# A change to a kernel

A Trainium2 kernel in Tile. Each change is traced through the code before it is run; then its result is given, and at the end why.

## The inputs

From the reference program:

~~~python
D_MODEL = 1024
BATCH = 1
SEQ = 1024
DEPTH = 1
SSM_GROUP = 16
SSM_GROUPS = D_MODEL // 32
SSM_WIDTH = SSM_GROUP * SSM_GROUPS
SSM_STATE = 64
DT_MIN = 1e-3
DT_MAX = 1e-1
FOX_HEAD_DIM = 64
FOX_HEADS = D_MODEL // 128
FOX_WIDTH = FOX_HEADS * FOX_HEAD_DIM
Q_BLOCK = 128
MEM_LEN = 256
MEM_HEADS = 4
MEM_HEAD_DIM = 128
MEM_WIDTH = MEM_HEADS * MEM_HEAD_DIM
FFN_HIDDEN = -(-8 * D_MODEL // (3 * 256)) * 256
N_BRANCHES = 2
RMS_EPS = 1e-6
SPLIT_Q = SSM_WIDTH
SPLIT_K = SPLIT_Q + FOX_WIDTH
SPLIT_V = SPLIT_K + FOX_WIDTH
SPLIT_F = SPLIT_V + FOX_WIDTH
SPLIT_G = SPLIT_F + FOX_HEADS
IN_WIDTH = SPLIT_G + N_BRANCHES * D_MODEL
kernel_name = "hybrid_s5_fox_gated_block"
~~~

The reference program's inputs, by name, type and shape:

~~~text
x: float32 [1, 1024, 1024]
mem: float32 [1, 256, 1024]
norm_mix: float32 [1, 1024]
w_in: float32 [1, 1024, 4104]
b_forget: float32 [1, 8]
lam_re: float32 [1, 32, 64]
lam_im: float32 [1, 32, 64]
log_dt: float32 [1, 32]
b_re: float32 [1, 32, 64, 16]
b_im: float32 [1, 32, 64, 16]
c_re: float32 [1, 32, 16, 64]
c_im: float32 [1, 32, 16, 64]
d_skip: float32 [1, 512]
w_glu: float32 [1, 512, 2048]
w_fox_o: float32 [1, 512, 1024]
w_mix_out: float32 [1, 1024, 1024]
norm_mem_q: float32 [1, 1024]
norm_mem_kv: float32 [1, 1024]
w_mem_q: float32 [1, 1024, 512]
w_mem_kv: float32 [1, 1024, 1024]
w_mem_o: float32 [1, 512, 1024]
norm_ffn: float32 [1, 1024]
w_ffn_in: float32 [1, 1024, 5632]
w_ffn_out: float32 [1, 2816, 1024]
norm_final: float32 [1024]
~~~

## The kernel

This version passes the check below. Parts that the changes do not touch are left out, as marked.

~~~python
from collections import namedtuple
from contextlib import ExitStack
import concourse.bass as bass
import concourse.tile as tile
from concourse import mybir
from concourse.masks import make_identity
from concourse._compat import with_exitstack
F32 = mybir.dt.float32
F32R = mybir.dt.float32r
I32 = mybir.dt.int32
BF16 = mybir.dt.bfloat16
AF = mybir.ActivationFunctionType
ALU = mybir.AluOpType
AX = mybir.AxisListType
PSUM = bass.MemoryType.PSUM
DRAM = bass.MemoryType.DRAM
P = 128
D = 1024
L = 1024
NT = 8
GRP = 32
NH = 8
DH = 64
ML = 256
MH = 4
FH = 2816
EPS = 1e-6
SLOT = 1040
WSLOT = 1088
NEG = -1.0e30
GATE_POOL = True
POOL_LO = False
Y_AT = (0, 4, 5, 6, 8, 9, 11, 15)
ORDER_HEAD = ("""
R0 u R1 u h l P0 P1 P2 l R2 P3 h u l h R3 P4 P5 h u R4 R5 P6 u h l l u h R6 R7
P7 l P8 L u R8 P9 R9 h u R10 R11 h l u h P10 l P11 M u h l P12 h E0 l u P13 P14 l u
P15 E1 h l
""", """
h l P0 u R0 u R1 l P1 u h u R2 P2 P3 h h l l R3 R4 u R5 h l u P4 u R6 h l R7
R8 P5 R9 h l P6 u R10 P7 h R11 u u l M h u h l l E0 h l u h l
""", """
Q8 R0 u y1 h Q9 u u Q10 l Q11 R1 Q12 Q13 R2 h l y2 h u Q14 Q15 X R3 u y6 l h l GF0 R4 l
h u R5 u l R6 R7 h R8 R9 y7 h l u R10 R11 GA0 h l l h u h GS0 y5 h l u l y3 GR0 Gp01
h u u l M
""", """
l GF1 h u u h Gp02 u l GA1 h Gp06 l u Gp07 y4 Gp05 h GS1 h l l u Gp03 GF2 u GF3 h l u l Gp11
GR1 Gp12 Gp16 h u h l l Gp04 GA2 u u Gp17 Gp15 h h GS2 Gp21 l Gp22 Gp13 GR2 h l u u h l Gp14
""")
ORDER_IN = """
Fm Fn G D0 D1 D2 F0 F1 D3 F2 F3 X24 Qm Qn R-1 Tm0 Tm1 Tm2 Tm3 Em0 Em1 W0 Em2 Em3 X6 W1 K0 D4 W2 K1 Q0 M D5 W3 j0 Q1 R0 k0 F4 K2 Q2 j1 W4 k1 S0v K3 F5 Q3 R1 j2 S1v W5 k2 V0 D6 j3 S2v k3 V1 S3v F6 | F7 D7 L T00 E00 T01 E01 T02 E02 T03 E03 W6 Q4 Q5 R2
T04 E04 T05 E05 V2 D8 T06 E06 T07 E07 W7 V3 S4v S5v W8 v D9 U00 Q6 Q7 R3 S6v S7v W9 Da u00
T10 E10 T11 E11 U10 Wa T12 E12 T13 E13 Db u10 T14 E14 U20 Wb T15 E15 T16 E16 T17 E17 u20 U30 P0 u30 P1 U01 P2 u01 U11 u11 P3 U21 P4 u21 U31 P5 u31
"""
ORDER_GLU = """
g0 A3 F4 p26 x0 p27 S3 g2 v01 p25 p31 v00 R3 p23 F5 p24 s2 g3 x1 p32 x2
"""
ORDER_TAIL = """
w0 v20 s0 m0 a0 p36 A4 p37 S4 a1 p35 p33 v30 v31 p41 g4 F6 p42 v21 R4 s1 p34 W0 s3 p46 g1 m2 v11 p47 A5 p45 v10
m1 p51 S5 p52 m3 a3 b0 R5 a2 p43 p44 o00 o01 b1 p56 F7 A6 o10 s4 v40 o11 w1 W1 g5 v41 S6 p57 p55 R6 e01 p61 p53
p54 p62 e02 v50 e07 p66 g6 s5 m4 p67 b2 e05 o20 A7 p65 o21 e06 v51 p63 p71 S7 w2 e03 R7 p64 b3 o30 v61 m5 o31 p72 p76
w3 s6 b4 W2 v60 g7 p77 p75 W3 e04 p73 p74 o40 m6 o41 v71 b5 s7 v70 e11 m7 o50 M1 o51 b6 e12 o60 o61 e17 e21 b7 o70
e22 e27 o71
"""
EXTRA = (5, 8, 8, 10, 11, 11, 14, 15, 15, 17, 18, 18, 21, 22, 22, 24, 24, 25, 26, 27, 28, 29, 30, 31)
MAGIC = 12582912.0
RSQRT_BITS = 1597463007.0
INV_LN2 = 1.4426950408889634
LN2_HI = 0.693359375
LN2_LO = -2.12194440e-4
INV_2PI = 0.15915494309189535
TWO_PI_1 = 6.28125
TWO_PI_2 = 1.934051513671875e-3
TWO_PI_3 = 6.283185307179586 - TWO_PI_1 - TWO_PI_2
MULT = [*range(1, 9), *range(0, 128, 8), *range(0, 1024, 128)]
EXP_C = [1.0 / 5040, 1.0 / 720, 1.0 / 120, 1.0 / 24, 1.0 / 6, 0.5, 1.0]
SIN_C = [1.0 / 6227020800, -1.0 / 39916800, 1.0 / 362880, -1.0 / 5040, 1.0 / 120, -1.0 / 6]
COS_C = [1.0 / 479001600, -1.0 / 3628800, 1.0 / 40320, -1.0 / 720, 1.0 / 24, -0.5]
def f32(ap):
    return ap.bitcast(F32)
def by_step(row, h):
    return row.rearrange("p (t c) -> p t c", t=8)[:, :, 64 * h:64 * h + 64]
def columns_of(ps):
    return ps.rearrange("p (c t) -> p t c", t=8)
class Act:
    def __init__(self, pool, tag, bufs, nk, n, kg=2, name="a", lazy=False):
        self.kg, self.width = kg, D // kg
        def mk(s, k, h):
            return pool.tile([P, D], F32R, tag=tag, bufs=bufs, name=f"{name}{s}{k}_{h}") \
                .rearrange("p (k c) -> p k c", k=kg)
        def half(h):
            for k in range(nk // kg):
                for s, t in (("h", self.hi), ("l", self.lo)):
                    t[k][h] = mk(s, k, h)
        n_h = n // self.width
        self.hi, self.lo = [[[None] * n_h for _ in range(nk // kg)] for _ in range(2)]
        self.half = half
        if not lazy:
            for t, s in ((self.hi, "h"), (self.lo, "l")):
                for k in range(nk // kg):
                    for h in range(n_h):
                        t[k][h] = mk(s, k, h)
    def rhs(self, k, h):
        return tuple(t[k // self.kg][h][:, k % self.kg, :] for t in (self.hi, self.lo))
    def tok(self, k, t, nk=1):
        h, o = divmod(t * P, self.width)
        i = k % self.kg
        return tuple(a[k // self.kg][h][:, i:i + nk, o:o + P] if nk > 1 else a[k // self.kg][h][:, i, o:o + P]
                     for a in (self.hi, self.lo))
def weave(main, side, lead=0):
    n, m, done = len(main) - lead, len(side), 0
    for i, f in enumerate(main):
        f()
        want = m if i + 1 == len(main) else max(0, (i + 1 - lead) * m // max(n, 1))
        while done < want:
            side[done]()
            done += 1
class Shared:
    def __init__(self, pool):
        self.pool = pool
    def tmp(self, name, dt=F32):
        return self.pool.tile([P, D], dt, tag="tmp", bufs=6, name=name)
    def half(self, name, dt=F32):
        return self.pool.tile([P, 512], dt, tag="half", bufs=8, name=name)
class Block:
    BANKS = {"mm": 3, "sc": 2, "pv": 2, "misc": 1}
    def __init__(self, ctx, tc):
        self.tc, self.nc = tc, tc.nc
        nc = self.nc
        self.V, self.A, self.G, self.T, self.S = nc.vector, nc.scalar, nc.gpsimd, nc.tensor, nc.sync
        self.const = ctx.enter_context(tc.tile_pool(name="const", bufs=1))
        self.small = ctx.enter_context(tc.tile_pool(name="small", bufs=3))
        self.wpool = ctx.enter_context(tc.tile_pool(name="wpool", bufs=4))
        self.dram = ctx.enter_context(tc.tile_pool(name="dram", bufs=1, space=DRAM))
        self.psum = ctx.enter_context(tc.tile_pool(name="psum", bufs=2, space=PSUM))
        self.ident = self.const.tile([P, P], F32, name="ident")
        make_identity(nc, self.ident)
        self.mhalf = self.const.tile([P, 2], F32, name="mhalf")
        nc.vector.memset(self.mhalf, -0.5)
        self.junk = self.const.tile([P, 512], BF16, name="junk")
        self.nbank = 0
    def bank(self, tag=None):
        if tag is None:
            self.nbank = (self.nbank + 1) % 5
            tag = ("mm", "sc", "mm", "sc", "mm")[self.nbank]
        return self.psum.tile([P, 512], F32, tag=tag, bufs=self.BANKS[tag], name=tag)
    def wload(self, src, pool_lo=False):
        cols = src.shape[-1]
        raw = self.wpool.tile([P, SLOT], F32, tag="raw", bufs=2, name="raw")
        self.S.dma_start(raw[:, :cols], src)
        hi = self.wpool.tile([P, WSLOT], F32R, tag="whi", name="whi")
        lo = self.wpool.tile([P, WSLOT], F32R, tag="wlo", name="wlo")
        self.split(hi[:, :cols], lo[:, :cols], raw[:, :cols], pool_lo)
        return hi, lo
    def wblock(self, src, nk, pool_lo=False):
        n = src.shape[-1]
        return tuple(t[:, :n].rearrange("p (k c) -> p k c", k=nk) for t in self.wload(src, pool_lo))
    def mm3(self, ps, lh, ll, rh, rl, first, last):
        T = self.T
        T.matmul(ps, lh, rh, start=first, stop=False)
        T.matmul(ps, lh, rl, start=False, stop=False)
        T.matmul(ps, ll, rh, start=False, stop=last)
    def gemm_t(self, ps, wh, wl, act, h, nk, k0=0):
        for k in range(nk):
            rh, rl = act.rhs(k, h)
            self.mm3(ps, wh[:, k0 + k, :], wl[:, k0 + k, :], rh, rl, k == 0, k == nk - 1)
    def split(self, hi, lo, src, pool_lo=False):
        self.A.copy(hi, src)
        (self.G if pool_lo else self.V).tensor_sub(lo, src, f32(hi))
    def rstd(self, src):
        ss = self.small.tile([P, 2], F32, name="ss")
        for i in range(2):
            self.A.activation(self.junk, src[:, 512 * i:512 * i + 512], AF.Square, scale=1.0 / 32, accum_out=ss[:, i:i + 1])
        return self.rsqrt(ss, parts=2)
    def rsqrt(self, ms, parts=1):
        G, n = self.G, ms.shape[-1] // parts
        v, r, t = [self.small.tile([P, n], F32, name=f"{s}{n}") for s in ("ms", "r0", "rt")]
        if parts == 2:
            G.tensor_scalar(out=v, in0=ms[:, 0:1], scalar1=ms[:, 1:2], scalar2=EPS, op0=ALU.add, op1=ALU.add)
        else:
            G.tensor_scalar(out=v, in0=ms, scalar1=EPS, scalar2=None, op0=ALU.add)
        G.tensor_tensor(out=r, in0=v, in1=self.mhalf[:, 0:n], op=ALU.pow)
        G.tensor_tensor(out=t, in0=r, in1=r, op=ALU.mult)
        G.tensor_tensor(out=t, in0=t, in1=v, op=ALU.mult)
        G.tensor_scalar(out=t, in0=t, scalar1=-0.5, scalar2=1.5, op0=ALU.mult, op1=ALU.add)
        G.tensor_tensor(out=r, in0=t, in1=r, op=ALU.mult)
        return r
    def rsqrt_dve(self, a, b):
        V = self.V
        v, m, ri = [self.small.tile([P, 1], dt, name=s) for s, dt in (("fv", F32), ("fm", F32), ("fr", I32))]
        r = f32(ri)
        V.tensor_scalar(out=v, in0=a, scalar1=b, scalar2=None, op0=ALU.add)
        V.tensor_scalar(out=ri, in0=v.bitcast(I32), scalar1=-0.5, scalar2=RSQRT_BITS, op0=ALU.mult, op1=ALU.add)
        V.tensor_scalar(out=m, in0=v, scalar1=-0.5, scalar2=None, op0=ALU.mult)
        for _ in range(3):
            V.scalar_tensor_tensor(out=v, in0=m, scalar=r, in1=r, op0=ALU.mult, op1=ALU.mult)
            V.scalar_tensor_tensor(out=r, in0=v, scalar=1.5, in1=r, op0=ALU.add, op1=ALU.mult)
        return r
    def bcast_gain(self, pool, g):
        gb = pool.tile([P, D], F32, tag="gbc", bufs=1, name="gbc")
        self.S.dma_start(gb, g.partition_broadcast(P))
        return gb
    def norm_scale(self, xs, src, r, gb, pool=False):
        if pool:
            self.A.activation(xs, src, AF.Copy, scale=r)
            self.G.tensor_mul(xs, xs, gb)
        else:
            self.V.scalar_tensor_tensor(out=xs, in0=src, scalar=r, in1=gb, op0=ALU.mult, op1=ALU.mult)
    def turn(self, xs, b, bank):
        ps = self.bank(bank)
        for k in range(4):
            self.T.transpose(ps[:, k * P:(k + 1) * P], xs[:, (4 * b + k) * P:(4 * b + k + 1) * P], self.ident)
        return ps
    def turned(self, ps, b, act, t):
        for i in range(0, 4, act.kg):
            hi, lo = act.tok(4 * b + i, t, act.kg)
            self.split(hi, lo, ps[:, i * P:(i + act.kg) * P].rearrange("p (k c) -> p k c", k=act.kg))
    def norm_turn(self, xs, act, t):
        for b in range(2):
            self.turned(self.turn(xs, b, ("misc", "pv")[b]), b, act, t)
    def warm(self, n):
        ps = self.bank("misc")
        one = self.ident.bitcast(BF16)
        for _ in range(n):
            self.T.matmul(ps[:, :2 * P], one[:, :P], one, start=True, stop=True)
    def exp_parts(self, tile_, X):
        V = self.V
        xc, k, r, p = [tile_(s) for s in ("xc", "k", "r", "p")]
        V.tensor_scalar(out=xc, in0=X, scalar1=-87.0, scalar2=88.0, op0=ALU.max, op1=ALU.min)
        V.tensor_scalar(out=k, in0=xc, scalar1=INV_LN2, scalar2=MAGIC, op0=ALU.mult, op1=ALU.add)
        V.tensor_scalar(out=k, in0=k, scalar1=-MAGIC, scalar2=None, op0=ALU.add)
        V.scalar_tensor_tensor(out=r, in0=k, scalar=-LN2_HI, in1=xc, op0=ALU.mult, op1=ALU.add)
        V.scalar_tensor_tensor(out=r, in0=k, scalar=-LN2_LO, in1=r, op0=ALU.mult, op1=ALU.add)
        V.tensor_scalar(out=p, in0=r, scalar1=EXP_C[0], scalar2=None, op0=ALU.mult)
        for c in EXP_C[1:]:
            V.scalar_tensor_tensor(out=p, in0=p, scalar=c, in1=r, op0=ALU.add, op1=ALU.mult)
        ib = tile_("ib").bitcast(I32)
        V.tensor_scalar(out=ib, in0=k, scalar1=127.0, scalar2=8388608.0, op0=ALU.add, op1=ALU.mult)
        return p, f32(ib)
    def sincos(self, pool, tmp_pool, X, n, tag):
        V = self.V
        def tl(s):
            return (pool if s in ("sn", "cs") else tmp_pool).tile([P, n], F32, name=f"{tag}_{s}")
        k, h, h2, s, c = tl("k"), tl("h"), tl("h2"), tl("s"), tl("c")
        V.tensor_scalar(out=k, in0=X, scalar1=INV_2PI, scalar2=MAGIC, op0=ALU.mult, op1=ALU.add)
        V.tensor_scalar(out=k, in0=k, scalar1=-MAGIC, scalar2=None, op0=ALU.add)
        V.scalar_tensor_tensor(out=h, in0=k, scalar=-TWO_PI_1, in1=X, op0=ALU.mult, op1=ALU.add)
        V.scalar_tensor_tensor(out=h, in0=k, scalar=-TWO_PI_2, in1=h, op0=ALU.mult, op1=ALU.add)
        V.scalar_tensor_tensor(out=h, in0=k, scalar=-TWO_PI_3, in1=h, op0=ALU.mult, op1=ALU.add)
        V.tensor_scalar(out=h, in0=h, scalar1=0.5, scalar2=None, op0=ALU.mult)
        V.tensor_mul(h2, h, h)
        V.tensor_scalar(out=s, in0=h2, scalar1=SIN_C[0], scalar2=None, op0=ALU.mult)
        for a in SIN_C[1:]:
            V.scalar_tensor_tensor(out=s, in0=s, scalar=a, in1=h2, op0=ALU.add, op1=ALU.mult)
        V.scalar_tensor_tensor(out=s, in0=s, scalar=1.0, in1=h, op0=ALU.add, op1=ALU.mult)
        V.tensor_scalar(out=c, in0=h2, scalar1=COS_C[0], scalar2=None, op0=ALU.mult)
        for a in COS_C[1:]:
            V.scalar_tensor_tensor(out=c, in0=c, scalar=a, in1=h2, op0=ALU.add, op1=ALU.mult)
        sn, cs = tl("sn"), tl("cs")
        V.scalar_tensor_tensor(out=sn, in0=c, scalar=1.0, in1=s, op0=ALU.add, op1=ALU.mult)
        V.tensor_scalar(out=sn, in0=sn, scalar1=2.0, scalar2=None, op0=ALU.mult)
        V.tensor_mul(cs, s, s)
        V.tensor_scalar(out=cs, in0=cs, scalar1=-2.0, scalar2=1.0, op0=ALU.mult, op1=ALU.add)
        return sn, cs, s
@with_exitstack
def hybrid_block_kernel(ctx: ExitStack, tc: tile.TileContext, x, mem, norm_in, w_u, w_qk, w_v, w_gate, b_forget,
                        ssm_par, w_glu, w_fox_o, w_mix_out, norm_mem_q, w_mem_q, w_mem_kv, w_mem_o,
                        norm_ffn, w_ffn_in, w_ffn_out, norm_final, out):
    B = Block(ctx, tc)
    nc, V, A, G, T, S = B.nc, B.V, B.A, B.G, B.T, B.S
    small, const, ident = B.small, B.const, B.ident
# ... lines 271 to 285 left out
    with tc.tile_pool(name="ssm", bufs=1) as sp:
        s5 = S5(B, sp, ssm_par)
        with tc.tile_pool(name="xin", bufs=1) as xp:
            stage_in(B, xp, s5, x, mem, norm_in, w_u, w_mem_kv, uT, u_d, kv_d)
        with tc.tile_pool(name="qp", bufs=1, reuse_waits="tile") as qp:
# ... lines 291 to 293 left out
    with tc.tile_pool(name="fox", bufs=1, reuse_waits="tile") as fp:
        Fox(B, fp, sh, uT, w_qk, w_v, b_forget[0], cum_d, rd_d, att_d).run(
            glu, mix_sums(B, sh, w_mix_out, ms_d), y_operands(B, lambda h: sh.tmp("fr") if h is not None else (
                sh.half("fh", F32R), sh.half("fl", F32R)), y_d, yo_d, 1))
    with tc.tile_pool(name="st2", bufs=1, reuse_waits="tile") as s2:
        stage_tail(B, big, s2, sh, xt, glu, att_d, gate_d, kv_d, w_fox_o, w_mix_out, ms_d, f_d, norm_mem_q, w_mem_q,
                   w_mem_o, norm_ffn[0], w_ffn_in, w_ffn_out, norm_final, out)
def stage_in(B, xp, s5, x, mem, norm_in, w_u, w_mem_kv, uT, u_d, kv_d):
    V, A, T, S, small = B.V, B.A, B.T, B.S, B.small
    junk = xp.tile([P, D], BF16, name="junk")
    mT = Act(xp, "mT", 4, 8, ML, kg=4, name="m")
    tiles, ss, rs, raw, w, ps, us, kv = {}, {}, {}, {}, {}, {}, [], []
# ... lines 306 to 310 left out
    def square(t):
        if t % 2 == 0:
            ss[t // 2] = small.tile([P, 2], F32, name="ss2")
# ... lines 314 to 367 left out
    def keys_scale(h):
        kt = ps["kt", h] = xp.tile([P, ML], F32, tag="kt", bufs=1, name="kt")
        V.tensor_mul(kt, ps.pop(("k", h))[:, :ML], rs["m"])
    def keys_out(h):
        if not kv:
            kv.extend(xp.tile([P, D], F32R, tag="kv", bufs=4, name="kv") for _ in range(4))
        cs = slice(h * ML, (h + 1) * ML)
        B.split(kv[0][:, cs], kv[1][:, cs], ps.pop(("kt", h)))
# ... lines 376 to 385 left out
    def values_out():
        for t in range(2):
            cs = slice(t * 512, (t + 1) * 512)
# ... lines 389 to 418 left out
    A.activation(junk[:, 0:2], B.mhalf, AF.Square)
# ... lines 420 to 423 left out
def ffn_operands(B, pool, w_ffn_in, f_d, j):
    V, S = B.V, B.S
    r = {}
    def fetch():
        for i in range(2):
            r[i] = pool.tile([P, D], F32, name=f"fr{i}")
# ... lines 430 to 441 left out
    V, S = B.V, B.S
# ... lines 443 to 469 left out
def stage_ssm(B, s5, qp, uT, w_gate, gate_d, u_d, y_d, yo_d, w_ffn_in, f_d):
# ... lines 471 to 476 left out
        ps = B.bank()
# ... lines 478 to 487 left out
    for q in range(4):
        todo[4 + 7 * q] = [lambda q=q: s5.turn_weights(q)]
        todo[5 + 7 * q] = [lambda q=q: s5.states(q, u_d)] + ([lambda q=q: s5.weights(q + 1)] if q < 3 else [])
        todo[9 + 7 * q] = [lambda q=q: s5.out(q), lambda q=q: s5.store(q, y_d)]
    extra = ffn_operands(B, qp, w_ffn_in, f_d, 0) + ffn_operands(B, qp, w_ffn_in, f_d, 1)
    def mk(h):
        if h is not None:
            return qp.tile([P, D], F32, name=f"fr{h}")
# ... lines 496 to 520 left out
def stage_tail(B, big, s2, sh, x, glu, att_d, gate_d, kv_d, w_fox_o, w_mix_out, ms_d, f_d, g_cols, w_mem_q, w_mem_o, g_ffn,
               w_ffn_in, w_ffn_out, g_fin, out):
    nc, V, A, G, T, S, small, ident = B.nc, B.V, B.A, B.G, B.T, B.S, B.small, B.ident
# ... lines 524 to 540 left out
    def fox_fetch(p):
        fraw[p] = slot(name="fr") if p < 2 else B.wpool.tile([P, SLOT], F32, tag="raw", bufs=2, name="raw")[:, :D]
# ... lines 543 to 548 left out
    def fox_gates(j):
        gbs[j] = [load(gate_d[D + j * P:D + (j + 1) * P, 512 * h:512 * h + 512], "gb") for h in range(2)]
    def fox_half(j, h):
# ... lines 552 to 557 left out
        gb = gbs[j][h]
        V.tensor_mul(gb, gb, po)
        V.tensor_add(sgs[j][:, 512 * h:512 * h + 512], sgs[j][:, 512 * h:512 * h + 512], gb)
# ... lines 561 to 579 left out
            t_ = (bslot if late else slot)(F32R, "mo")
            ops[n, p] = t_[:, :512], t_[:, 512:]
            B.split(*ops[n, p], src)
        chain = (1, 2, 7, 5, 6, 3, 4)
        ahead = {1: 7, 2: 5, 5: 6, 6: 3}
        return [(n, lambda n=n: op(n, ahead.get(n))) for n in chain]
    wm = {}
    def mix_weights(n):
        for q in range(2):
            raw = B.wpool.tile([P, SLOT], F32, tag="raw", bufs=2, name="raw")[:, :D]
            if n > 3:
                S.dma_start(raw, ms_d[n, q])
            else:
                for i in range(2):
                    S.dma_start(raw[:, 512 * i:512 * i + 512],
                                w_mix_out[2 * (2 * q + i) + (n > 1)][:, 512 * (n > 2):512 * (n > 2) + 512])
            hl = [B.wpool.tile([P, WSLOT], F32R, tag=t_, name=t_)[:, :D] for t_ in ("whi", "wlo")]
            B.split(*hl, raw)
            for i in range(2):
                wm[n, 2 * q + i] = [t_[:, 512 * i:512 * i + 512] for t_ in hl]
    def token(t):
        j = int(t[1])
        if t[0] == "e":
            if j not in todo:
                todo[j] = dict(operands(j))
            return todo[j][int(t[2])]
        return {"a": lambda: att_load(j), "w": lambda: fox_fetch(j), "W": lambda: fox_split(j), "b": lambda: fox_gates(j),
                "o": lambda: fox_half(j, int(t[2])), "M": lambda: mix_weights(j)}.get(t[0]) or glu.token(t)
    glu.spare = lambda: slot(name="sg")
    with B.tc.manual_schedule():
        for t in ORDER_TAIL.split():
            token(t)()
    B.tc.no_sync_barrier()
    MORDER = (1, 2, 6, 7, 5, 4, 3)
    H = {}
    u2 = Act(s2, "t", NS2, 8, L, name="u2", lazy=True)
    msets = [[B.bank(t_) for t_ in tags] for tags in (("mm", "mm", "mm", "sc"), ("misc", "pv", "pv", "sc"))]
    def residual(t):
        H[t] = bslot(name=f"h{t}")
        S.dma_start(H[t], x[t])
    def mix(n, p, i):
        hi, lo = ops[n, p]
        wh, wl = wm[n, p]
        ps = msets[n in (2, 7, 4)][i]
        gi = slice(i * P, (i + 1) * P)
        for k, (l_, r_) in enumerate(((hi, wh), (hi, wl), (lo, wh))):
            T.matmul(ps, l_[:, gi], r_, start=(n < 3 or n == 7) and p == 0 and k == 0, stop=p == 3 and k == 2,
                     skip_group_check=True)
    def mix_add(n, i):
        t, c, op = {1: (4, 0, ALU.add), 2: (4, 0, ALU.add), 6: (0, 0, ALU.add), 7: (0, 1, ALU.subtract),
                    5: (0, 1, ALU.subtract), 4: (0, 0, ALU.add), 3: (4, 1, ALU.subtract)}[n]
        h = H[t + i][:, 512 * c:512 * c + 512]
        V.tensor_tensor(out=h, in0=h, in1=msets[n in (2, 7, 4)][i], op=op)
    xss = {}
    gcol = s2.tile([P, 8], F32, name="gcol")
    S.dma_start(gcol, g_cols)
    def norm_rows(t):
        xs = xss[t] = bslot(name="xs")
        V.tensor_scalar(out=xs, in0=H[t], scalar1=B.rstd(H[t]), scalar2=None, op0=ALU.mult)
    def norm_cols(half, k):
        ps = B.bank(("misc", "pv", "pv")[k % 3])
        for i in range(4):
            T.transpose(ps[:, i * P:(i + 1) * P], xss[4 * half + i][:, k * P:(k + 1) * P], ident)
        g = gcol[:, k:k + 1]
        hi, lo = u2.rhs(k, half)
        A.activation(hi, ps, AF.Copy, scale=g)
        V.scalar_tensor_tensor(out=lo, in0=ps, scalar=g, in1=f32(hi), op0=ALU.mult, op1=ALU.subtract)
    left = "e31 e32 e37 e15 e25 e35 e16 e26 e36 e13 e23 e33 e14 e24 e34".split()
    def drain(n):
        for t in left[:n]:
            token(t)()
        del left[:n]
    drain(2)
    mix_weights(2)
    for i in range(4):
        residual(4 + i)
    for m, n in enumerate(MORDER[:5]):
        for p in range(4):
            for i in range(4):
                mix(n, p, i)
            drain(3)
        for i in range(4):
            if n == 2:
                residual(i)
            mix_add(n, i)
        mix_weights(MORDER[m + 2])
    wq = []
    u2.half(0)
    steps = [(n, i) for n in (4, 3) for i in range(4)]
    for m, (n, i) in enumerate(steps):
        for p in range(4):
            mix(n, p, i)
        mix_add(n, i)
        if m in (1, 2, 3, 4):
            norm_rows(m - 1)
        if m > 5:
            for k in range(3 * (m - 6), 3 * (m - 5)):
                norm_cols(0, k)
        if m % 4 == 3:
            wq += [B.wblock(w_mem_q[h], 8) for h in range(len(wq), len(wq) + 2)]
    for k in range(6, 8):
        norm_cols(0, k)
    u2.half(1)
    qT = Act(big, "big", 16, 4, L, name="mq")
    def mem_q(h, hf):
        ps = B.bank()
        B.gemm_t(ps, *wq[h], u2, hf, 8)
        B.split(*qT.rhs(h, hf), ps)
    for h in range(MH):
        mem_q(h, 0)
        if h == 0:
            for t in range(4, 8):
                norm_rows(t)
        else:
            for k in range(8)[3 * (h - 1):3 * h]:
                norm_cols(1, k)
    kth, ktl, vh, vl = [slot(F32R, "kv") for _ in range(4)]
# ... lines 697 to 699 left out
    def mem_scores(hf, b, tt):
        t = 4 * hf + tt
        pe = sh.half("pe")
        mx = small.tile([P, 2], F32, name="mx")
        sm = small.tile([P, 2], F32, name="sm")
        ps = B.bank("mm")
# ... lines 706 to 710 left out
        V.tensor_reduce(out=mx, in_=ps.rearrange("p (h k) -> p h k", h=2), axis=AX.X, op=ALU.max)
        V.tensor_scalar(out=mx, in0=mx, scalar1=-sc, scalar2=None, op0=ALU.mult)
# ... lines 713 to 717 left out
        G.tensor_tensor(out=pev, in0=pev, in1=sm.unsqueeze(2).to_broadcast([P, 2, ML]), op=ALU.mult)
# ... lines 719 to 729 left out
    def mem_values(hf, b):
# ... lines 731 to 733 left out
        for i in range(2):
            ps = B.bank("pv")
            for kt in range(2):
                cs = slice(kt * 512 + (2 * b + i) * P, kt * 512 + (2 * b + i + 1) * P)
                ks = slice(512 * kt, 512 * kt + 512)
                B.mm3(ps, vh[:, cs], vl[:, cs], pts[b][i][0][:, ks], pts[b][i][1][:, ks], kt == 0, kt == 1)
            B.split(oh[b][:, i * 512:(i + 1) * 512], ol[b][:, i * 512:(i + 1) * 512], ps)
    def mem_out(t):
        oh, ol = oT[t // 4]
        for c in range(2):
            cs = slice(512 * c, 512 * c + 512)
# ... lines 745 to 749 left out
            V.tensor_add(H[t][:, cs], H[t][:, cs], ps)
# ... lines 751 to 782 left out
    def norm_blocks(t):
        i = t % 4
        xs = s2.tile([P, D], F32, tag="xs", bufs=1, name="xs")
        B.norm_scale(xs, H[t], B.rstd(H[t]), gf)
        S.dma_start(h_d[t], H[t])
        ps = [B.turn(xs, b, ("misc", "pv")[b]) for b in range(2)]
# ... lines 789 to 802 left out
        V.scalar_tensor_tensor(out=a12, in0=a11, scalar=-1.0, in1=a12, op0=ALU.mult, op1=ALU.subtract)
# ... lines 804 to 878 left out
        V.scalar_tensor_tensor(out=c1, in0=c1, scalar=-1.0, in1=b3, op0=ALU.mult, op1=ALU.subtract)
# ... lines 880 to 883 left out
        V.scalar_tensor_tensor(out=g[:, :512], in0=b1, scalar=-1.0, in1=a0, op0=ALU.mult, op1=ALU.mult)
        prod(j, 4, b3, False)
        add = V.tensor_add(a1, a1, b3)
# ... lines 887 to 903 left out
        V.scalar_tensor_tensor(out=s24[:, :512], in0=a21, scalar=-1.0, in1=a11, op0=ALU.mult, op1=ALU.subtract)
        V.scalar_tensor_tensor(out=s24[:, 512:], in0=s24[:, :512], scalar=-1.0, in1=a12, op0=ALU.mult,
                               op1=ALU.subtract)
# ... lines 907 to 909 left out
    def out_fetch(p, ins):
        wout[p] = s2.tile([P, D], F32, tag="gbc", bufs=1, name="wo1"), s2.tile([P, D], F32, tag="xs", bufs=1, name="wo2")
# ... lines 912 to 968 left out
    ops, Hf = {}, {}
    ssq = small.tile([P, 2 * NT], F32, name="ssq", bufs=1)
# ... lines 971 to 983 left out
    def o_mm(m, i):
        n, p = seq[m]
        hi, lo = ops[m]
        ps = sets[n in (2, 7, 4)][i]
        gi = slice(i * P, (i + 1) * P)
        for k, (l_, r_) in enumerate(((hi, hi), (hi, lo), (lo, hi))):
            T.matmul(ps, l_[:, gi], r_[:, 512:], start=n < 3 and p == 0 and k == 0 or n == 7 and p == 0 and k == 0,
                     stop=p == NP - 1 and k == 2, skip_group_check=True)
    def o_add(n, i):
        t, c, op = {1: (0, 0, ALU.add), 2: (0, 0, ALU.add), 6: (4, 0, ALU.add), 7: (4, 1, ALU.subtract),
                    5: (4, 1, ALU.subtract), 4: (4, 0, ALU.add), 3: (0, 1, ALU.subtract)}[n]
        h = Hf[t + i][:, 512 * c:512 * c + 512]
        V.tensor_tensor(out=h, in0=h, in1=sets[n in (2, 7, 4)][i], op=op)
    def square(t, c):
        return A.activation(B.junk, Hf[t][:, 512 * c:512 * c + 512], AF.Square, scale=1.0 / 32,
                     accum_out=ssq[:, 2 * t + c:2 * t + c + 1])
    def finish(t):
        r = B.rsqrt(ssq[:, 2 * t:2 * t + 2], parts=2)
        for c in range(2):
            cs = slice(512 * c, 512 * c + 512)
            V.scalar_tensor_tensor(out=Hf[t][:, cs], in0=Hf[t][:, cs], scalar=r, in1=gfin[:, cs], op0=ALU.mult,
                                   op1=ALU.mult)
            S.dma_start(out[t][:, cs], Hf[t][:, cs])
    for m in range(4):
        o_get(m)
    sets = [[B.bank(t_) for t_ in ("sc", "sc", "misc", "mm")]]
    for i in range(4):
        o_mm(0, i)
    end(NF - 1)
    for m in range(4, AHEAD):
        o_get(m)
    gated(NP - 1)
    out_sums(NP - 1, 1)
    gfin = B.bcast_gain(s2, g_fin)
    sets.append([B.bank(t_) for t_ in ("mm", "mm", "pv", "pv")])
    for m, (n, p) in enumerate(seq):
        if n == 3 and p >= NP - LAST:
            break
        for i in range(4 if m else 0):
            o_mm(m, i)
        if m + AHEAD < len(seq):
            o_get(m + AHEAD)
        if n < 3 and p in (2, 4, 6, 8):
            t = 4 * (n - 1) + p // 2 - 1
            Hf[t] = slot(name="hf")
            S.dma_start(Hf[t], h_d[t])
        if p == NP - 1:
            for i in range(4):
                o_add(n, i)
                if n in (2, 5):
                    square(i if n == 2 else 4 + i, n // 3)
                if n == 4:
                    square(4 + i, 0)
                    finish(4 + i)
    h0, h1 = slice(0, 512), slice(512, D)
    rs, hg = {}, {}
    for i in range(2):
        raw = B.wpool.tile([P, SLOT], F32, tag="raw", bufs=2, name="hg")
        hg[2 * i], hg[2 * i + 1] = raw[:, h0], raw[:, h1]
    def gained(t, out_, cs):
        V.tensor_mul(out_, Hf[t][:, cs], gfin[:, cs])
    def scaled(t, on, cs):
        src = Hf[t][:, cs] if cs is h0 else hg[t]
        if on is A:
            A.activation(Hf[t][:, cs], src, AF.Copy, scale=rs[t])
        else:
            V.tensor_scalar(out=Hf[t][:, cs], in0=src, scalar1=rs[t], scalar2=None, op0=ALU.mult)
    def store(t, cs, q=S):
        q.dma_start(out[t][:, cs], Hf[t][:, cs])
    def added(i):
        for m in range(len(seq) - LAST, len(seq)):
            o_mm(m, i)
        o_add(3, i)
        square(i, 1)
        if i < 3:
            rs[i] = B.rsqrt(ssq[:, 2 * i:2 * i + 2], parts=2)
    for i in range(4):
        gained(i, Hf[i][:, h0], h0)
    part = small.tile([P, 1], F32, name="part", bufs=1)
    V.tensor_scalar(out=part, in0=ssq[:, 6:7], scalar1=EPS, scalar2=None, op0=ALU.add)
    with B.tc.manual_schedule():
        added(0)
        gained(0, hg[0], h1)
        added(1)
        gained(1, hg[1], h1)
        scaled(0, A, h0)
        added(2)
        gained(2, hg[2], h1)
        scaled(0, V, h1)
        store(0, slice(0, D))
        scaled(1, A, h0)
        added(3)
        scaled(1, V, h1)
        store(1, slice(0, D))
        gained(3, hg[3], h1)
        scaled(2, A, h0)
        scaled(2, A, h1)
        store(2, slice(0, D))
        rs[3] = B.rsqrt_dve(part, ssq[:, 7:8])
        scaled(3, V, h1)
        store(3, h1)
        scaled(3, A, h0)
        store(3, h0, A)
class Glu:
    def __init__(self, B, sh, big, yo_d, w_glu, gate_d):
        self.B, self.sh, self.big, self.yo_d, self.w_glu, self.gate_d = B, sh, big, yo_d, w_glu, gate_d
        self.y, self.w, self.raw, self.ev, self.out, self.val, self.ga, self.parts = {}, {}, {}, {}, {}, {}, {}, {}
    def load_y(self, n):
        for p in range(2):
            t = self.big.tile([P, D], F32R, tag="big", name="yo")
            self.B.S.dma_start(f32(t), self.yo_d[p, n])
            self.y[n, p] = t[:, :512], t[:, 512:]
    def first(self, j):
        self.split(j, (1, 2, None, 3))
    def token(self, t):
        j = int(t[1])
        if t[0] == "p":
            if j not in self.parts:
                self.parts[j] = dict(zip("1267534", self.steps(j)))
            return self.parts[j][t[2]]
        return {"F": lambda: self.fetch(j), "A": lambda: self.first(j), "S": lambda: self.sums(j), "R": lambda: self.rest(j),
                "g": lambda: self.gates(j), "v": lambda: self.gate_value(j, int(t[2])), "s": lambda: self.gate(j),
                "m": lambda: self.gated(j)}[t[0]]
    def fetch(self, j):
        self.raw[j] = self.B.wpool.tile([P, SLOT], F32, tag="raw", bufs=2, name="raw")[:, :D]
        self.B.S.dma_start(self.raw[j], self.w_glu[j])
    def gates(self, j):
        self.ga[j] = [self.sh.half("ga") for _ in range(2)]
        for h, ga in enumerate(self.ga[j]):
            self.B.S.dma_start(ga, self.gate_d[j * P:(j + 1) * P, 512 * h:512 * h + 512])
    def split(self, j, names, pool_lo=False):
        pair = [self.B.wpool.tile([P, WSLOT], F32R, tag=t, name=t)[:, :D] for t in ("whi", "wlo")]
        self.B.split(*pair, self.raw[j], pool_lo)
        for i, n in enumerate(names):
            self.w[j, n] = [t[:, 256 * i:256 * i + 256].rearrange("p (k c) -> p k c", k=2) for t in pair]
    def sums(self, j):
        G = self.B.G
        b11, b21, b12, b22 = [self.raw[j][:, 256 * i:256 * i + 256] for i in range(4)]
        for d, a in ((b21, b22), (b11, b12), (b12, b22), (b21, b11), (b22, b11)):
            G.tensor_add(d, d, a)
    def rest(self, j):
        self.split(j, (5, 4, 7, 6), POOL_LO)
        del self.raw[j]
    def prod(self, j, n, ps, first):
        wh, wl = self.w.pop((j, n))
        for k in range(2):
            hi, lo = self.y[n, k]
            for i, (l_, r_) in enumerate(((wh, hi), (wh, lo), (wl, hi))):
                self.B.T.matmul(ps, l_[:, k, :], r_, start=first and k == 0 and i == 0, stop=k == 1 and i == 2,
                                skip_group_check=True)
    def steps(self, j):
        B, ev = self.B, self.ev
        early = j < 2
        def p1():
            ev[j, 1] = B.bank("mm")
            self.out[j] = self.spare() if j == 6 else self.sh.tmp("sg")
# ... lines 1140 to 1173 left out
    def gated(self, j):
        for h, v in enumerate(self.val.pop(j)):
            cs = slice(512 * h, 512 * h + 512)
            self.B.V.tensor_mul(self.out[j][:, cs], self.out[j][:, cs], v)
class S5:
    def __init__(self, B, sp, par):
        self.B, self.sp, self.raw = B, sp, par
# ... lines 1181 to 1187 left out
        self.mult = raw[:, 1584:]
    def prepare(self, xp):
        B, sp, cT, bb, par = self.B, self.sp, self.cT, self.braw, self.par
        V, A, G = B.V, B.A, B.G
# ... lines 1192 to 1196 left out
        V.scalar_tensor_tensor(out=dt, in0=p_, scalar=1.0, in1=s_, op0=ALU.add, op1=ALU.mult)
# ... lines 1198 to 1207 left out
        V.scalar_tensor_tensor(out=R.rearrange("p j k -> p (j k)"), in0=p_, scalar=1.0, in1=s_, op0=ALU.add, op1=ALU.mult)
        p1, s1 = [t_.rearrange("p (j k) -> p j k", j=16)[:, :, 0] for t_ in (p_, s_)]
        em = pt("em", [16])
        V.scalar_tensor_tensor(out=em, in0=s1, scalar=-1.0, in1=s1, op0=ALU.add, op1=ALU.bypass)
# ... lines 1212 to 1215 left out
        sn, cs, sh = [t_.rearrange("p (j k) -> p j k", j=16)
                      for t_ in B.sincos(sp, xp, mt.rearrange("p j k -> p (j k)"), 16 * nm, "trg")]
        yield
        self.sn, self.cs = sn, cs
# ... lines 1220 to 1231 left out
        V.scalar_tensor_tensor(out=xr, in0=t1, scalar=-2.0, in1=xr, op0=ALU.mult, op1=ALU.add)
# ... lines 1233 to 1249 left out
        V.tensor_tensor(out=self.bb[0], in0=bb[0], in1=bc(qr), op=ALU.mult)
        V.tensor_tensor(out=tb, in0=bb[1], in1=bc(qi), op=ALU.mult)
        V.tensor_sub(self.bb[0], self.bb[0], tb)
        V.tensor_tensor(out=self.bb[1], in0=bb[1], in1=bc(qr), op=ALU.mult)
        V.tensor_tensor(out=tb, in0=bb[0], in1=bc(qi), op=ALU.mult)
# ... lines 1255 to 1266 left out
    def weights(self, q):
        B, t2 = self.B, self.t2
        V, A, G = B.V, B.A, B.G
        j4 = slice(4 * q, 4 * q + 4)
# ... lines 1271 to 1275 left out
        fv = [t_.rearrange("p (j t n) -> p j t n", j=4, t=8) for t_ in self.fb]
        w1, w2 = t2("w1"), t2("w2")
        w1v, w2v = [w[:, :448].rearrange("p (j t n) -> p j t n", j=4, t=7) for w in (w1, w2)]
        for o, (bx, by), op in ((0, (0, 1), ALU.subtract), (1, (1, 0), ALU.add)):
            G.tensor_tensor(out=w1v, in0=bpow(self.ld[0], 7), in1=bvec(self.bb[bx], 7), op=ALU.mult)
            G.tensor_tensor(out=w2v, in0=bpow(self.ld[1], 7), in1=bvec(self.bb[by], 7), op=ALU.mult)
            G.tensor_tensor(out=fv[o][:, :, 0:7, :], in0=w1v, in1=w2v, op=op)
            G.tensor_copy(fv[o][:, :, 7, :], self.bb[o][:, j4, :])
# ... lines 1284 to 1287 left out
        for o in range(2):
            G.tensor_tensor(out=gv[0], in0=bpow(self.la[0], 8), in1=bvec(self.cT[o], 8), op=ALU.mult)
            G.tensor_tensor(out=gv[1], in0=bpow(self.la[1], 8), in1=bvec(self.cT[1 - o], 8), op=ALU.mult)
            for two in range(2):
                h = slice(64 * two, 64 * two + 64)
# ... lines 1293 to 1312 left out
    def turn_weights(self, q):
        B = self.B
        V, A, G, T, S = B.V, B.A, B.G, B.T, B.S
# ... lines 1316 to 1321 left out
        ps = B.bank("misc")
# ... lines 1323 to 1327 left out
        V.tensor_tensor(out=W, in0=ps[:, :P].rearrange("p (g m) -> p g m", g=8), in1=self.dm[:, 8 * q:8 * q + 8, :],
                        op=ALU.add)
# ... lines 1330 to 1335 left out
    def states(self, q, u_d):
        B, t2 = self.B, self.t2
        V, A, G, T, S = B.V, B.A, B.G, B.T, B.S
# ... lines 1339 to 1359 left out
        V.tensor_tensor_scan(out=sr, data0=self.r8t, data1=a1, initial=0.0, op0=ALU.mult, op1=ALU.add)
        V.tensor_tensor_scan(out=si, data0=self.r8t, data1=a3, initial=0.0, op0=ALU.mult, op1=ALU.add)
# ... lines 1362 to 1369 left out
        for two in range(2):
            h = slice(64 * two, 64 * two + 64)
# ... lines 1372 to 1376 left out
        B = self.B
# ... lines 1378 to 1387 left out
    def store(self, q, y_d):
        self.B.S.dma_start(y_d[q].rearrange("t m g c -> (t m) (g c)"), self.yf)
Projection = namedtuple("Projection", "load parts evac")
class Fox:
    def __init__(self, B, fp, sh, uT, w_qk, w_v, b_forget, cum_d, rd_d, att_d):
        self.B, self.fp, self.sh, self.uT, self.w_qk, self.w_v, self.b_forget = B, fp, sh, uT, w_qk, w_v, b_forget
        self.cum_d, self.rd_d, self.att_d = cum_d, rd_d, att_d
    def values_of_v(self, fetches, sums, y_ops):
        B, fp, uT = self.B, self.fp, self.uT
        V, A, G = B.V, B.A, B.G
# ... lines 1398 to 1438 left out
        B, fp, V, S = self.B, self.fp, self.B.V, self.B.S
# ... lines 1440 to 1443 left out
        V.tensor_tensor(out=xl.rearrange("p (t h) -> p t h", t=NT), in0=self.fl,
                        in1=bfb.unsqueeze(1).to_broadcast([P, NT, NH]), op=ALU.add)
        V.tensor_scalar(out=ax, in0=xl, scalar1=-1.0, scalar2=None, op0=ALU.mult)
        V.tensor_tensor(out=ax, in0=ax, in1=xl, op=ALU.min)
        pp, sc = B.exp_parts(lambda s: tmp[5 + "xc k r p ib".split().index(s)], ax)
        V.scalar_tensor_tensor(out=ee, in0=pp, scalar=1.0, in1=sc, op0=ALU.add, op1=ALU.mult)
        V.tensor_scalar(out=s_, in0=ee, scalar1=2.0, scalar2=None, op0=ALU.add)
# ... lines 1451 to 1453 left out
        V.tensor_scalar(out=ee, in0=s2, scalar1=1.0 / 17, scalar2=None, op0=ALU.mult)
        for d in (15, 13, 11, 9, 7, 5, 3):
            V.scalar_tensor_tensor(out=ee, in0=ee, scalar=1.0 / d, in1=s2, op0=ALU.add, op1=ALU.mult)
        V.scalar_tensor_tensor(out=ee, in0=ee, scalar=1.0, in1=s_, op0=ALU.add, op1=ALU.mult)
        V.tensor_scalar(out=xl, in0=xl, scalar1=0.0, scalar2=None, op0=ALU.min)
        self.logged = V.scalar_tensor_tensor(out=xl, in0=ee, scalar=-2.0, in1=xl, op0=ALU.mult, op1=ALU.add).ins
        self.logf = xl
    def cumulate(self):
        B, fp, xl = self.B, self.fp, self.logf
        V, A, G, T, S = B.V, B.A, B.G, B.T, B.S
# ... lines 1464 to 1475 left out
        for b in range(2):
            cs = slice(512 * b, 512 * b + 512)
# ... lines 1478 to 1480 left out
    def setup(self):
        fp, G = self.fp, self.B.G
# ... lines 1483 to 1489 left out
        G.affine_select(out=self.tri[:, 384:512], in_=self.tri[:, 384:512], pattern=[[-1, P]], compare_op=ALU.is_ge,
                        fill=NEG, base=0, channel_multiplier=1)
        self.trk = fp.tile([P, P], F32, name="trk")
        G.memset(self.trk, 0.0)
        G.affine_select(out=self.trk, in_=self.trk, pattern=[[1, P]], compare_op=ALU.is_ge, fill=NEG, base=0,
                        channel_multiplier=-1)
        self.pj, self.mc, self.pvs, self.num, self.spread = {}, {}, {}, {}, {}
        self.hi_todo, self.lo_todo = [], []
    def project(self, h):
        B = self.B
        V, A, S = B.V, B.A, B.S
# ... lines 1501 to 1506 left out
            B.split(wh, wl, raw)
            self.pj[h] = [t.rearrange("p (k c) -> p k c", k=8) for t in (wh, wl)]
        def part(hf, k):
            if k == 0:
                self.pj[h, hf] = B.bank("mm")
            wh, wl = self.pj[h]
            rh, rl = self.uT.rhs(k, hf)
            B.mm3(self.pj[h, hf], wh[:, k, :], wl[:, k, :], rh, rl, k == 0, k == 7)
        def evac(hf):
            cs = slice(512 * hf, 512 * hf + 512)
            S.dma_start(f32(K1[64:66, cs]), self.cum_d[h][:, cs])
            S.dma_start(f32(Q1[66:68, cs]), self.cum_d[h][:, cs])
            ps = self.pj.pop((h, hf))
            A.activation(Q1[0:64, cs], ps[0:64, :], AF.Copy, scale=0.125)
            A.copy(K1[0:64, cs], ps[64:128, :])
            V.scalar_tensor_tensor(out=Q2[64:128, cs], in0=ps[0:64, :], scalar=0.125, in1=f32(Q1[0:64, cs]),
                                   op0=ALU.mult, op1=ALU.subtract)
            V.tensor_sub(K2[0:64, cs], ps[64:128, :], f32(K1[0:64, cs]))
            A.activation(Q2[0:64, cs], ps[0:64, :], AF.Copy, scale=0.125)
            A.copy(K2[64:128, cs], ps[64:128, :])
        return Projection(load, [lambda hf=hf, k=k: part(hf, k) for hf in range(2) for k in range(8)],
                          [lambda: evac(0), lambda: evac(1)])
    def row_max(self, h):
        B = self.B
        K1, K2, Q1, Q2 = self.hb[h % 2]
        def unit(qb, b):
            if qb == 0:
                self.mc[h] = B.small.tile([P, 2, NT], F32, name="mc")
                B.V.memset(self.mc[h][:, 1, :], -3.0e38)
            mc = self.mc[h]
            n = min(512, (qb + 1) * P - 512 * b)
            ps = B.bank("misc" if qb%2 else "mm")
            B.T.matmul(ps[:, :n], Q1[0:68, qb * P:(qb + 1) * P], K1[0:68, 512 * b:512 * b + n], start=True, stop=True)
            if b == qb // 4:
                B.V.tensor_tensor_reduce(out=B.junk[:, :n], in0=ps[:, :n], in1=self.tri[:, 512 - n:512], scale=1.0,
                                         scalar=-3.0e38, op0=ALU.add, op1=ALU.max, accum_out=mc[:, 0, qb:qb + 1])
            else:
                B.V.tensor_reduce(out=mc[:, 1, qb:qb + 1], in_=ps, axis=AX.X, op=ALU.max)
        return [lambda qb=qb, b=b: unit(qb, b) for qb in range(NT) for b in range(qb // 4 + 1)]
    def max_row(self, h):
        B = self.B
        mc = self.mc.pop(h)
        B.V.tensor_tensor(out=mc[:, 0, :], in0=mc[:, 0, :], in1=mc[:, 1, :], op=ALU.max)
        pm = B.bank("misc")
        B.T.transpose(pm[0:NT, 0:P], mc[:, 0, :], B.ident)
        mr = B.small.tile([NT, P], F32R, tag="mr", bufs=1, name="mr")
        B.V.tensor_scalar(out=mr, in0=pm[0:NT, 0:P], scalar1=-1.0, scalar2=None, op0=ALU.mult)
        B.S.dma_start(f32(self.hb[h % 2][2][68:69, :]).rearrange("o (a b) -> o a b", a=NT), f32(mr))
    def scores(self, h, qc, kt):
        B, fp = self.B, self.fp
        V, A, G, T = B.V, B.A, B.G, B.T
        K1, K2, Q1, Q2 = self.hb[h % 2]
        off = max(0, kt * P - 512 * qc)
        q = slice(512 * qc + off, 512 * qc + 512)
        k = slice(kt * P, (kt + 1) * P)
        ps = B.bank("sc")
        T.matmul(ps[:, off:], K1[0:69, k], Q1[0:69, q], start=True, stop=False)
        T.matmul(ps[:, off:], K2[:, k], Q2[:, q], start=False, stop=True)
        if kt * P >= 512 * qc:
            V.tensor_add(ps[:, off:off + P], ps[:, off:off + P], self.trk)
        ph = self.sh.half("ph", F32R)
        pl = fp.tile([P, 512], F32R, tag="pl", bufs=4, name="pl")
        pf = self.sh.half("pf")
        self.exp = A.activation(pf[:, off:], ps[:, off:], AF.Exp).ins
        if (qc, kt) in ((0, 2), (1, 0), (1, 2), (1, 4)):
            V.tensor_copy(ph[:, off:], pf[:, off:])
            G.tensor_sub(pl[:, off:], pf[:, off:], f32(ph[:, off:]))
        else:
            A.copy(ph[:, off:], pf[:, off:])
            V.tensor_sub(pl[:, off:], pf[:, off:], f32(ph[:, off:]))
        self.hi_todo.append((h, qc, kt, off, ph, pl))
    def values_hi(self):
        u = h, qc, kt, off, ph, pl = self.hi_todo.pop(0)
        self.lo_todo.append(u)
        if kt == 0:
            if qc == 0:
                self.num[h] = self.fp.tile([65, L], F32, tag="num", name="num")
            self.pvs[h, qc] = self.B.bank("pv")
        ps = self.pvs[h, qc]
        va, vl = self.vh[kt // 2][:, kt % 2, h, :], self.vl[kt // 2][:, kt % 2, h * DH:(h + 1) * DH]
        self.B.T.matmul(ps[0:65, off:], va, ph[:, off:], start=kt == 0, stop=False)
        self.B.T.matmul(ps[0:64, off:], vl, ph[:, off:], start=False, stop=False)
    def values_lo(self):
        h, qc, kt, off, ph, pl = self.lo_todo.pop(0)
        ps = self.pvs[h, qc]
        last = kt == 4 * qc + 3
        self.B.T.matmul(ps[0:65, off:], self.vh[kt // 2][:, kt % 2, h, :], pl[:, off:], start=False, stop=last)
        if last:
            self.B.A.copy(by_step(self.num[h], qc), columns_of(ps[0:65, :]))
            if qc == 1:
                self.final = self.finish(h)
    def finish(self, h):
        B, S = self.B, self.B.S
        num = self.num.pop(h)
        rc = B.small.tile([P, NT], F32, name="rc")
        S.dma_start(rc, num[64:65, :].rearrange("o (p c) -> o p c", c=NT))
        rb = []
        def spread():
            B.V.reciprocal(rc, rc)
            S.dma_start(self.rd_d[h].rearrange("(p c) -> p c", c=NT), rc)
            rb.append(self.fp.tile([64, L], F32, tag="rb", bufs=2, name="rb"))
            self.spread[h] = S.dma_start(rb[0], self.rd_d[h].partition_broadcast(64)).ins
        def quotient():
            B.V.tensor_mul(num[0:64, :], num[0:64, :], rb[0])
        def parts():
            hi = self.fp.tile([64, L], F32R, tag="rb", bufs=2, name="ahi")
            lo = self.fp.tile([64, L], F32R, tag="rb", bufs=2, name="alo")
            B.split(hi, lo, num[0:64, :])
            for i, a in enumerate((hi, lo)):
                S.dma_start(self.att_d[i, h * DH:(h + 1) * DH, :], f32(a))
        if h == NH - 1:
            return spread, quotient, parts
        spread()
        quotient()
        parts()
    def run(self, glu, extra, y_ops):
        B, fp, S = self.B, self.fp, self.B.S
        self.values_of_v(*extra, y_ops)
        self.setup()
        def load_y(n):
            with B.tc.issue_after(self.spread[NH - 4]):
                glu.load_y(n)
# ... lines 1629 to 1638 left out
        units = [(qc, kt) for qc in range(2) for kt in range(4 * qc + 4)]
# ... lines 1640 to 1704 left out
def kernel(**inputs):
# ... lines 1706 to 1715 left out
    for i, (shape, dtype) in enumerate(_OUTS):
        dt = _mybir.dt.from_np(_np.dtype(dtype))
        args.append(nc.dram_tensor(f"out_{i}_dram", shape, dt, kind="ExternalOutput").ap())
# ... lines 1719 to 1721 left out
    got = tuple(r.results[0][f"out_{i}_dram"] for i in range(len(_OUTS)))
    return got[0]
~~~

## The check

Each version is built for the chip and then run in the instruction-level simulator with its race detector on. The run must end, and the outputs must be finite and agree with the reference within bounds. A version can fail by a data race, a semaphore race, a deadlock, NaN or inf, wrong values, a read of memory that it has not written, or a refusal by the build. The simulator fills memory that was never written with NaN and refuses most reads of bytes that still belong to an earlier tile. Tile gives a tile its slot at its first write; tiles of one tag take their slots in the order in which the code first writes them, while other ready work may be reordered; a deadlock over slots is found when the kernel is built. The race detector takes semaphore waits and drains, with what follows from them, as order. Queue order serves between TensorE's matmuls and transposes, except in the row-tile case below; on another engine it does not order a compute instruction's write after an earlier compute instruction's read, whatever the distance. It also counts as data races, when nothing orders them, two engines on one PSUM bank and 32-partition quadrant, reads included; two matmuls from different row tiles of one tiling mode into one bank and quadrant; and two Pool instructions in which different Q7 cores both read or both write the same 16 partitions, the cores being counted from each operand's start partition. A wait on an engine's compute instruction covers its earlier compute instructions. Most reads of SBUF or PSUM bytes last written under another tensor's name are refused, padding included.

## Change 1, to the kernel above

~~~diff
--- before.py
+++ after.py
@@ -1562,12 +1562,13 @@
         ps = B.bank("sc")
         T.matmul(ps[:, off:], K1[0:69, k], Q1[0:69, q], start=True, stop=False)
         T.matmul(ps[:, off:], K2[:, k], Q2[:, q], start=False, stop=True)
-        if kt * P >= 512 * qc:
-            V.tensor_add(ps[:, off:off + P], ps[:, off:off + P], self.trk)
         ph = self.sh.half("ph", F32R)
         pl = fp.tile([P, 512], F32R, tag="pl", bufs=4, name="pl")
         pf = self.sh.half("pf")
         self.exp = A.activation(pf[:, off:], ps[:, off:], AF.Exp).ins
+        if kt * P >= 512 * qc:
+            G.affine_select(out=pf[:, off:off + P], in_=pf[:, off:off + P], pattern=[[1, P]], compare_op=ALU.is_ge,
+                            fill=0.0, base=0, channel_multiplier=-1)
         if (qc, kt) in ((0, 2), (1, 0), (1, 2), (1, 4)):
             V.tensor_copy(ph[:, off:], pf[:, off:])
             G.tensor_sub(pl[:, off:], pf[:, off:], f32(ph[:, off:]))
~~~

### Trace

1. The diff has one hunk, in `Fox.scores`. It removes `V.tensor_add(ps[:, off:off + P], ps[:, off:off + P], self.trk)`, a VectorE read and write of an "sc" PSUM bank. It adds, after the Exp, `G.affine_select` on `pf[:, off:off + P]` in place, SBUF tag "half", fp32, [128, 128]. There is no new tile, tag or semaphore. `self.trk` is still written in `setup`, with its scores-side reader gone.

2. Geometry of the mask. `off = max(0, kt * P - 512 * qc)`. First trip qc=0, kt=0: off=0, columns 0:128, queries 0..127, keys 0..127. Middle trip qc=0, kt=3: off=384, columns 384:512, queries and keys 384..511. For qc=1, kt=0..3 the condition 0..384 >= 512 is false, so no mask; every key precedes every query. Last trip qc=1, kt=7: off=384, queries and keys 896..1023. All masked blocks are diagonal and fit the 512-column tile.

3. Is the predicate the same? The old mask was built by `pattern=[[1, P]], compare_op=ALU.is_ge, fill=NEG, base=0, channel_multiplier=-1`, kept where column - partition >= 0. Partitions are keys (`K1[0:69, k]` is stationary) and columns are queries. The new call has the same pattern, base and multiplier, with fill 0.0. The old path gave exp of about -1e30, which is 0. The surviving values and the zeros agree.

4. Is the operand legal? The skill's PSUM page bars GpSimd from PSUM. `pf = self.sh.half("pf")` comes from `self.pool.tile([P, 512], dt, tag="half", ...)` with default F32; the Exp and the later Pool subtraction already use it. The partner `G.tensor_sub(pl, pf, ph)` reads it on Pool, and Pool cannot reach PSUM, so this is SBUF. Start partition is 0 and 128 partitions are used, so each Q7 core keeps its own 16.

5. Who writes `pf` before the select? `A.activation(pf[:, off:], ps[:, off:], AF.Exp)` covers off..511, which contains off..off+127. The bank's columns off..511 are written by both matmuls over the same `ps[:, off:]`. No unwritten byte is read.

6. Ordering. The chain was PE, V add, A exp, then copy and subtraction. It is now PE, A exp, G select, then the `ph` copy on A or V and the `pl` subtraction on V or G. Tile sees that these accesses to `pf` overlap and adds the waits: select after Exp, copy after select, subtraction after both. With kt=2, qc=0 the copy is on V and the subtraction on G behind the select. The removed V access takes its PSUM waits with it; Exp then depends on the matmuls directly, and the next user of the bank waits for Exp. Nothing is left unordered.

7. Can it hang? Slots: `ph`, `pl`, `pf` are first written by ph copy, pl subtraction and Exp in the same relative order as before: `pf`, `ph`, `pl`. The select adds a Pool wait on an earlier-coded Exp and an ACT or V wait on an earlier-coded select. Every new edge points forward in code order, so they close no cycle. The printed lines set `self.exp` and do not read it.

8. Does Exp now overflow? Row 68 of Q1 carries minus the row maximum, and `row_max` takes it with `self.tri` on the diagonal, thus over allowed keys only. A masked key therefore may exceed it. Its score contains the difference of cumulated log forget values, positive for later keys: up to 127 steps. At about 0.4 per step that adds 51, finite in fp32; at about 0.8 per step it adds 102, past the fp32 exp limit near 88.7, and an inf would land in `pf`.

9. Would such an inf matter? The select replaces exactly those positions before `ph` and `pl` read them, so a true select stops it from reaching matmuls. An inf on the way could still be flagged. The size turns on `b_forget` and the forget weights, whose draw is not printed. The printed code shows only `b_forget[0]` added to `self.fl`. The question stays open, leaning on a positive forget bias that keeps the sum well below 88.

10. Weighing: mask geometry, operand legality, written bytes, order and slots all close. The riskiest new access is the unmasked Exp into `pf`, followed by the Pool select that overwrites the future keys before `A.copy(ph[:, off:], pf[:, off:])`. The only route to failure is an overflow in that interval, possible but not shown. The forecast is a pass with that reservation.

Verdict before the run: it passes the check (chance of passing: 62 in 100).

### Result

The version produced NaN or inf.

~~~text
NonfiniteError: dt.float32@sc_3504_set:[[512, 128], [1, 512]]_acted has 1689 nonfinite elements, 2.57720947265625%
~~~

## Trying a fix

Step 8 found it, and step 9 the flag before the select: the message names Exp's `sc` source, and its 1689 nonfinite elements are 2.577 percent of 128 by 512. The mask must reach future scores before `AF.Exp`; SBUF `pf` lets Pool keep that work.

~~~diff
--- before.py
+++ after.py
@@ -1566,8 +1566,11 @@
         pl = fp.tile([P, 512], F32R, tag="pl", bufs=4, name="pl")
         pf = self.sh.half("pf")
-        self.exp = A.activation(pf[:, off:], ps[:, off:], AF.Exp).ins
+        src = ps
         if kt * P >= 512 * qc:
+            A.copy(pf[:, off:], ps[:, off:])
             G.affine_select(out=pf[:, off:off + P], in_=pf[:, off:off + P], pattern=[[1, P]], compare_op=ALU.is_ge,
-                            fill=0.0, base=0, channel_multiplier=-1)
+                            fill=NEG, base=0, channel_multiplier=-1)
+            src = pf
+        self.exp = A.activation(pf[:, off:], src[:, off:], AF.Exp).ins
         if (qc, kt) in ((0, 2), (1, 0), (1, 2), (1, 4)):
             V.tensor_copy(ph[:, off:], pf[:, off:])
~~~

Finite scores are copied to `pf`, future ones become `NEG`, and Exp turns those into zero; allowed scores keep their values. `pf` is still the first of the three tiles written, no space is added, and all new waits run forward. The added risk is the ACT, Pool, ACT round trip against the schedule in the left-out lines. That risk is small beside the cured overflow. Chance of passing: 88 in 100.

The patched version passed the check.

The pass confirms that masking before `AF.Exp` cures the overflow, and Pool keeps the mask; the patched version was not run on a chip. The cause's "The mask must reach future scores before `AF.Exp`" is too strong: capping the scores first and selecting afterwards would also keep Exp finite. Given up are the select after Exp and its `fill=0.0`; masked tiles gain an ACT copy. `self.trk` stays without a printed reader.

## Why change 1 failed

The check refuses a nonfinite result of an Exp instruction, even an intermediate one. Row 68 of `Q1` bounds only permitted scores, because `row_max` adds `self.tri` on the diagonal. Before the change, `self.trk` protected the rest by bringing future scores to about -1e30 ahead of Exp. On a chip the select would probably overwrite the infs before `ph` and `pl` read them; this was not run.

The trace in hindsight. Step 8 reached the cause: "an inf would land in `pf`". Steps 9 and 10 then let it go, "leaning on a positive forget bias that keeps the sum well below 88". Nothing printed gives that bias, so the lean was an assumption.

A neutral estimate was available. `xl` ends as a log-sigmoid; a logit of zero costs ln 2, about 0.693 per step, and 127 steps make 88.0, just under the limit of 88.7 before any spread of logits or query-key products. The trace's own 0.8 gave 102. The burden lay with showing the exponent bounded.

Step 9's question whether an inf that is overwritten later matters should have weighed against a pass: the check lists NaN or inf as a failure of its own, without limiting it to outputs, and the first run confirms that an intermediate one counts. The patched version passed with the same predicate on Pool ahead of Exp, which bears out steps 2 and 3 on the mask's geometry.

To carry over. When a causal mask moves from before an exponential to after it, check that the subtracted maximum also covers the masked scores; if it covers only permitted ones, bound the masked exponent with numbers, since an inf at the exponential's output fails this check even if a later select overwrites it.
